# A change to a kernel

A Trainium2 kernel in raw Bass. Each change is traced through the code before it is run; then its result is given, and at the end why.

## The inputs

From the reference program:

~~~python
D_MODEL = 1024
BATCH = 1
SEQ = 256
DEPTH = 2
MOBA_HEADS = 8
HEAD_DIM = 64
MOBA_BLOCK = 256
MOBA_TOPK = 3
MOBA_Q_CHUNK = 16
MLA_HEADS = 8
MLA_Q_LORA = 384
MLA_KV_LORA = 256
MLA_NOPE = 64
MLA_ROPE = 32
MLA_V = 64
ROPE_THETA = 10000.0
DIFF_HEADS = 4
DIFF_QK = 64
DIFF_V = 2 * DIFF_QK
PLE_DIM = 256
Q_BLOCK = 128
NORM_EPS = 1e-5
NEG = -1e30
MOBA_W = MOBA_HEADS * HEAD_DIM
MLA_W = MLA_HEADS * MLA_V
DIFF_W = DIFF_HEADS * DIFF_V
DIFF_QK_W = DIFF_HEADS * 2 * DIFF_QK
IN_SIZES = (MOBA_W, MOBA_W, MOBA_W, MOBA_W,
            MLA_Q_LORA, MLA_KV_LORA, MLA_ROPE, MLA_W,
            DIFF_QK_W, DIFF_QK_W, DIFF_W, DIFF_W)
IN_WIDTH = sum(IN_SIZES)
N_BRANCH = 3
ALPHA = (2 * DEPTH) ** 0.25
BETA = (8 * DEPTH) ** -0.25
D_MIX = D_MODEL
GROUP_DIM = 64
W_A = D_MIX // 4
W_SSD = D_MIX // 2
W_CONF = D_MIX - W_A - W_SSD
A_CONV = 3
SSD_HEAD_DIM = 64
SSD_HEADS = W_SSD // SSD_HEAD_DIM
SSD_GROUPS = 2
SSD_STATE = 128
SSD_CONV = 4
SSD_CHUNK = 128
CONF_KERNEL = 31
def setup_inputs(seed=0):
    out = dict(first_inputs(seed))
    for name, value in second_inputs(seed + 1).items():
        if name != "x":
            out[name + "_2"] = value
    return out
def setup_inputs(seed=0):
    import zlib
    import numpy as np
    out = dict(_drawn_inputs(seed))
    spreads = {}
    factors = {'mla_q_norm_g': 8.0,
     'mla_kv_norm_g': 8.0,
     'diff_lambda': 2.862,
     'diff_subln_g': 8.0,
     'b_merge': 8.0,
     'conf_ln_g_2': 4.339,
     'conf_ln_b_2': 5.741,
     'norm_final_2': 8.107,
     'conv_ssd_b_2': 3.349,
     'ssd_norm_w_2': 3.432,
     'norm_ffn_2': 2.703}
    for name, (base, spread) in spreads.items():
        noise = np.random.default_rng([zlib.crc32(name.encode()), seed]).standard_normal(out[name].shape)
        drawn = base * np.exp(spread * noise) if base else spread * noise
        out[name] = __import__('jax').numpy.asarray(drawn.astype(out[name].dtype))
    for name, factor in factors.items():
        out[name] = (out[name] * factor).astype(out[name].dtype)
    return out
~~~

## The kernel

This version passes the check below. Parts that the changes do not touch are left out, as marked.

~~~python
from contextlib import ExitStack
import numpy as np
import concourse.bass as bass
from concourse import mybir
F32 = mybir.dt.float32
ACT = mybir.ActivationFunctionType
ALU = mybir.AluOpType
AX = mybir.AxisListType
P = 128
S = 256
TT = S // P
D = 1024
DT = D // P
LAYERS = 2
HEADS = 8
HD = 64
ROPE = 32
MLA_D = HD + ROPE
DIFF_HEADS = 4
ALPHA = (2 * LAYERS) ** 0.25
# ... lines 21 to 24 left out
FFE = 3584
# ... lines 26 to 31 left out
BANKS = 4
BANKS2 = 8
# ... lines 34 to 64 left out
    half = ROPE // 2
# ... lines 66 to 81 left out
class Signal:
    def __init__(self, handle, per=0):
        self.h, self.per = handle, per
# ... lines 85 to 96 stand in the diff
        return sum(o == self.owner[g] for o in self.owner[:g + 1])
    def count(self, owner):
# ... lines 99 to 114 stand in the diff
    ("aq0", "a"), ("aq1", "a"), ("ak0", "v"), ("ak1", "v"), ("av0", "a"), ("av1", "a"), ("A", 0),
    ("dq0", "a"), ("dq1", "a"), ("dk0", "v"), ("B", 0), ("dk1", "v"), ("V", 0), ("A", 1),
    ("dv0", "a"), ("dv1", "a"), ("B", 1), ("mc0", "a"), ("V", 1), ("A", 2),
# ... lines 118 to 122 left out
    ("cz0", "v"), ("cz1", "v"), ("V", 4), ("A", 5), ("dn0", "a"), ("dn1", "a"),
    ("mg0", "a"), ("mg1", "a"), ("B", 5), ("mg2", "a"), ("mg3", "a"), ("V", 5),
# ... lines 125 to 133 stand in the diff
    + [("w_in", c, 256, 8) for c in range(3232, 3232 + 1536, 256)]
    + [("w_in", 2048, 256, 8), ("w_in", 2304, 256, 8), ("w_in", 2560, 160, 8), ("w_in", 1536, 256, 8)]
    + [("w_uq", c, 192, 3) for c in range(0, 768, 192)] + [("w_ukv", 0, 1024, 2)]
    + [("w_in", c, 256, 8) for c in (1792, 2720, 2976, 4768, 5024)]
    + [x for n, w in enumerate(("w_a", "w_b", "w_c"))
# ... lines 139 to 157 left out
ORDER2 = ([("ms", "a"), ("gg", "a"), ("gv", "v"), ("xb0", "a"), ("xb1", "a"), ("dt", "v"), ("xb2", "a"), ("xb3", "a"),
# ... lines 159 to 169 left out
def build_kernel(nc, a, out):
    ctx = ExitStack()
    with ctx:
        def sb(name, shape, stack=ctx):
            return stack.enter_context(nc.sbuf_tensor(name, shape, F32))
        def sb_r(name, shape, stack=ctx):
            return stack.enter_context(nc.sbuf_tensor(name, shape, mybir.dt.float32r))
        def sem(name):
            return ctx.enter_context(nc.semaphore(name))
        def signal(name, per=0):
            return Signal(sem(name), per)
        bank = [ctx.enter_context(nc.psum_tensor(f"bank{i}", [P, 512], F32)) for i in range(8)]
        m0 = ExitStack()
        ring = sb("ring", [P, RING, SLOT], m0)
        whi = sb_r("weights_high", [P, 2, SLOT], m0)
        wlo = sb_r("weights_low", [P, 2, SLOT], m0)
        m0.close()
        ring_e = sb("ring_experts", [P, RING + 4, SLOT])
        cst = sb("cst", [P, C_END])
        xT = sb("xT", [P, DT, S])
        m0 = ExitStack()
        xh = sb_r("x_high", [P, DT, S], m0)
# ... lines 192 to 198 stand in the diff
        m1 = ExitStack()
        m0 = ExitStack()
        mh = sb_r("merged_high", [P, DT, S], m0)
        m0.close()
        aqk = sb("aqk", [P, 8, S], m1)
        dqk = sb("dqk", [P, 8, S], m1)
        m0 = ExitStack()
        ml = sb_r("merged_low", [P, DT, S], m0)
        m0.close()
# ... lines 208 to 211 left out
        qb = sb("qb", [P, HEADS, S], m1)
        kb = sb("kb", [P, HEADS, S], m1)
        mv = sb("mv", [P, TT, 512], m1)
        rot = sb("rot", [P, 2, 512], m1)
        m0 = ExitStack()
# ... lines 217 to 220 left out
        xl = sb_r("x_low", [P, DT, S], m1)
        m0 = ExitStack()
# ... lines 223 to 227 left out
        pleT = sb("pleT", [P, DT, S], m1)
        tmp = sb("tmp", [P, 2, 512], m1)
        rstd = sb("rstd", [P, 4, S], m1)
# ... lines 231 to 233 left out
        lam_p = sb("lam_p", [P, 2, HD], m1)
        lam = sb("lam", [P, 4], m1)
# ... lines 236 to 247 stand in the diff
        cat = sb("cat", [P, DT, S], m2)
        rs2 = sb("rs2", [P, 4, S], m2)
        q2 = sb("q2", [P, P2_END], m2)
        bc = q2[:, Q_BC:Q_BC + 16]
        m0 = ExitStack()
        yeh = sb_r("result_e_high", [P, D], m0)
        m0.close()
        hf = sb("hf", [P, 2, 2, S], m2)
        m0 = ExitStack()
# ... lines 257 to 283 left out
        m0 = ExitStack()
        hfh = sb_r("hidden_high", [P, 2, 2, S], m0)
        hfl = sb_r("hidden_low", [P, 2, 2, S], m0)
        m0.close()
# ... lines 288 to 291 left out
        yt = sb("yt", [P, 2, S], m3)
        hh = sb_r("h_high", [P, DT, S], m3)
# ... lines 294 to 300 stand in the diff
        put = sb_r("put", [P, S], m2)
        hd = sb("hd", [P, 512], m2)
        hdTh = sb_r("hidden_turned_high", [P, 4, P], m2)
# ... lines 304 to 309 stand in the diff
        ewl = sb_r("expert_weights_low", [P, SPLITS_E, SLOT], m2)
        m2.close()
# ... lines 312 to 327 left out
        def unit_wait(eng, n):
            eng.wait_ge(landed[n % RING].h, 16 * (n // RING + 1))
# ... lines 330 to 333 left out
        par_in = signal("params_landed", 16)
# ... lines 335 to 341 stand in the diff
                                    "probs_turned", "probsT_ready", "pv_full", "y_ready"))
# ... lines 343 to 350 left out
        mgd = signal("merged", 8)
        y_high, y_split = signal("branch_high", 3), signal("branch_low", 3)
# ... lines 353 to 359 stand in the diff
        vlink = signal("vector_step")
# ... lines 361 to 366 left out
        def views(b, n=2):
            return bank[b][:, :].rearrange("p (t s) -> p t s", t=n)
# ... lines 369 to 389 left out
        FFN_UNITS = ["gate", "up"] * 2 + ["down"] + ["gate", "up"] + ["down"] * 2
# ... lines 391 to 395 left out
        HS = FFE // 512
# ... lines 397 to 412 left out
        out_full, out_done = signal("out_rows_ready"), sem("out_written")
# ... lines 414 to 420 stand in the diff
            eng.wait_ge(e_used.h, turn * UNITS_E + s * 6 + (m + 1))
        @block.sync
        def _(sp):
# ... lines 424 to 426 left out
            for layer in range(LAYERS):
                for u, (name, c0, cols, k) in enumerate(UNITS1[layer]):
                    sp.wait_ge(*slot_freed(layer * N_UNITS1 + u))
                    src = {"p": "p", "w_a": "w_branch_a", "w_b": "w_branch_b", "w_c": "w_branch_c",
# ... lines 431 to 505 left out
        pad0, eps_set = sem("pads_cleared"), sem("eps_set")
# ... lines 507 to 514 left out
        put_full, put_ready = signal("gates_turned", 1), signal("gatesT_ready", 1)
        ye_high, ye_done = signal("result_e_high", 2), signal("result_e_out", 2)
        comb_full = signal("combine_full", 4)
        comb = signal("combined", 4)
        rt_top, rt_exp, rt_mask, rt_place, htok_full, htok_ready, htokl_ready, x_done = (
# ... lines 520 to 524 left out
        def _(pe):
# ... lines 526 to 597 left out
            def layer_body(layer):
                unit, splits = [0], [0]
                def turn_to(kind):
                    at = unit[0]
                    unit[0] += 1
                    u, before = TAKEN1[layer][at], TAKEN1[layer][at - 1]
# ... lines 604 to 611 left out
                def take_split(name, x=(xh, xl)):
# ... lines 613 to 615 left out
                    assert SPLIT1[q] == name
                    return q % 2, lo_done.at(layer, 2 * q + 1), x, full
# ... lines 618 to 624 stand in the diff
                    for t in range(2):
                        for kk in range(k):
# ... lines 627 to 630 left out
                    ins.then_inc(full.h, 1)
# ... lines 632 to 690 left out
                for name, who in ORDER1:
# ... lines 692 to 734 left out
                    elif name[:1] == "r":
                        if name == "rk":
                            G1.wait_drained(pe, layer, "mc2")
                            src, width = kr[0:MLA_D, :], S
                        else:
                            j = int(name[2])
                            G1.wait_drained(pe, layer, f"uq{j}")
                            src, width = qb[0:MLA_D, 2 * j:2 * j + 2, :], 2 * S
# ... lines 743 to 787 left out
                    elif name in ("lm", "lv"):
                        b = begin(name)
                        src, ready = (merged, r2_ready) if name == "lm" else (sq, ln_sq)
# ... lines 791 to 1041 left out
            def turn_places(turn, pair, buf, half):
                pe.wait_ge(picked.h, picked.at(pair, half + 1))
                pe.wait_ge(gates_in.h, gates_in.at(pair, half + 1))
                slots = slice(half * P, half * P + P)
                for t in range(TT):
                    pe.transpose(bank[5][:, t * P:(t + 1) * P], pick[:, buf, t, slots].bitcast(F32), ident)
                for t in range(TT):
                    ins = mm(bank[5][:, S:S + 2], pick[:, buf, t, slots].bitcast(F32), gsel[:, buf, t, :], t == 0,
                             t == TT - 1)
                ins.then_inc(put_full.h, 1)
# ... lines 1052 to 1102 left out
            def middle_step(turn, side, s):
                pe.wait_ge(mo_g.h, turn * HS + s + 2)
                project_e(turn, 10, 0, 0, side, s)
                turn_hidden(turn, s + 1)
                project_e(turn, 11, 1, 0, side, s)
                project_e(turn, 12, 0, 1, side, s)
                pe.wait_ge(hT_ready.h, turn * HS + s + 2)
                down_e(turn, 13, 1, s)
                project_e(turn, 14, 1, 1, side, s)
                down_e(turn, 15, 0, s)
            def expert(turn, pair, side, before=None, following=None, ahead=None):
                pe.wait_ge(mo_g.h, turn * HS + 1)
# ... lines 1115 to 1117 left out
                if before is not None:
                    pe.wait_ge(ye_done.h, ye_done.at(turn, 0))
                    pe.wait_ge(put_ready.h, put_ready.at(turn, 0))
                    combine(before, (0, 1, 2), (5, 6, 7))
                project_e(turn, 6, 0, 1, side)
                pe.wait_ge(hT_ready.h, turn * HS + 1)
                down_e(turn, 7, 1, first=True)
                project_e(turn, 8, 1, 1, side)
                if before is not None:
                    pe.wait_ge(comb.h, comb.at(before, 1))
                    combine(before, (3,), (5,))
                down_e(turn, 9, 0)
                if ahead is not None:
# ... lines 1131 to 1145 stand in the diff
                    pe.wait_ge(mo_g.h, turn * HS + HS)
                    project_e(turn, 40, 0, 0, following)
                    turn_hidden(turn, HS - 1)
                    project_e(turn, 41, 1, 0, following)
                    project_e(turn, 42, 0, 1, following)
                    pe.wait_ge(hT_ready.h, turn * HS + HS)
# ... lines 1152 to 1154 left out
                else:
                    turn_hidden(turn, HS - 1)
                    pe.wait_ge(hT_ready.h, turn * HS + HS)
                    down_e(turn, 40, 1)
                    down_e(turn, 41, 0)
            def finish(turn):
                pe.wait_ge(comb.h, comb.at(turn, 0))
                pe.wait_ge(ye_done.h, ye_done.at(turn, 2))
                pe.wait_ge(put_ready.h, put_ready.at(turn, 1))
# ... lines 1164 to 1172 left out
            with pe.Fori(0, OVER) as k:
                with pe.If(n_over > k):
                    pe.wait_ge(comb.h, comb.at(k + EXPERTS, 0))
# ... lines 1176 to 1186 left out
        def _(act):
            def fn(dst, src, func, **kw):
                return nc.scalar.activation(dst, src, func, **kw)
            def copy(dst, src, scale=1.0):
                return nc.scalar.activation(dst, src, ACT.Copy, scale=scale)
            def split(slot, landed_at, q_slot, free, halves=(0, 1), width=P):
                act.wait_ge(landed[slot].h, landed_at)
                for t in halves:
                    if free:
# ... lines 1196 to 1202 stand in the diff
                    if q >= 2:
                        turn, before = layer, SPLIT1[q - 2]
                    elif layer:
                        turn, before = layer - 1, SPLIT1[q - 2]
                    else:
                        return
                    if half_width(before) == S:
                        other = half_width((SPLIT1 + SPLIT1)[q]) != S
                        G1.wait_full(act, turn, before[:2] + str(int(before[2]) + (1 if other else t)))
                    elif half_width((SPLIT1 + SPLIT1)[q]) == S:
                        G1.wait_full(act, turn, before)
                    elif t == 0 and before[1] != "v":
                        act.wait_ge(used.h, layer * len(SPLIT1) + q - 1)
                    else:
                        G1.wait_full(act, turn, before)
                split(n % RING, 16 * (n // RING + 1), q % 2, free, halves, half_width((SPLIT1 + SPLIT1)[q]))
            def drain(layer, name, dst, scale=1.0, rows=slice(0, P)):
                b = G1.wait_full(act, layer, name)
                copy(dst, views(b)[rows], scale).then_inc(dr_a.h, 1)
            def drain_ple(layer, j):
                drain(layer, f"pl{j}", pleT[:, 2 * j:2 * j + 2, :])
            def inv_std(dst, src, e, log, at_log):
                fn(dst, src, ACT.Ln, bias=eps[:, e:e + 1]).then_inc(log, 1)
                act.wait_ge(log, at_log)
                return fn(dst, dst, ACT.Exp, scale=-0.5)
            def drained_at(layer, name):
                return dr_a.at(layer, G1.nth(G1.index(name)))
# ... lines 1230 to 1236 left out
            def layer_body(layer):
# ... lines 1238 to 1252 left out
                def take_y(n):
# ... lines 1254 to 1256 left out
                    copy(y[:, t0:t0 + 2, :], views(7)).then_inc(y_ready.h, 1)
                def after(name, halves=(0, 1)):
                    split1(layer, SPLIT1.index(name) + 2, halves)
                def gate_tanh(name, k):
# ... lines 1261 to 1263 left out
                    fn(tmp[:, k % 2, :], bank[b][:, :], ACT.Tanh, scale=0.5).then_inc(z_tanh.h, 1)
                def branch_high(n, c):
# ... lines 1266 to 1274 stand in the diff
                    b = G1.wait_full(act, layer, f"mg{j}")
                    if j >= 4:
                        G1.wait_drained(act, layer, f"b{'abc'[j // 4 - 1]}{j % 4}")
                    for t in range(2):
                        ins = fn(gates[:, 2 * (j % 4) + t, :], views(b)[:, t, :], ACT.Tanh, scale=0.5,
                                 bias=par2[:, 2 * j + t:2 * j + t + 1])
                    ins.then_inc(dr_a.h, 1)
                scale = HD ** -0.5
                split1(layer, 1)
                after("aq0")
                drain(layer, "aq0", aqk[:, 0:2, :], scale)
                after("aq1")
                drain(layer, "aq1", aqk[:, 2:4, :], scale)
# ... lines 1288 to 1290 left out
                drain(layer, "av0", av[:, :, 0:S])
                after("av1")
                drain(layer, "av1", av[:, :, S:512])
                after("dq0", (0,))
                exps(0)
                after("dq0", (1,))
                drain(layer, "dq0", dqk[:, 0:2, :], scale)
                after("dq1")
                drain(layer, "dq1", dqk[:, 2:4, :], scale)
                act.wait_ge(lamp.h, lamp.at(layer, 1))
                fn(lam[:, 0:2], lam[:, 0:2], ACT.Exp).then_inc(lame.h, 1)
                after("dk0")
# ... lines 1303 to 1311 stand in the diff
                take_turned(1)
                def latent(i):
                    b = G1.wait_full(act, layer, f"mc{i}")
                    copy(cq[:, 2 * i:2 * i + 2, :], views(b))
                    fn(gates[:, 2 * i:2 * i + 2, :], views(b), ACT.Square).then_inc(dr_a.h, 1)
                after("mc0")
# ... lines 1318 to 1325 left out
                copy(kr[HD:MLA_D, :], views(b)[HD:MLA_D, 1, :]).then_inc(dr_a.h, 1)
                take_turned(2)
                b = G1.wait_full(act, layer, "ms")
                inv_std(rstd[:, 0:2, :], views(b), 1, dr_a.h, drained_at(layer, "ms")).then_inc(ms_std.h, 1)
# ... lines 1330 to 1332 left out
                for j in range(4):
                    drain(layer, f"uq{j}", qb[0:MLA_D, 2 * j:2 * j + 2, :], MLA_D ** -0.5, slice(0, MLA_D))
                for j in range(4):
                    drain(layer, f"kn{j}", kb[0:HD, 2 * j:2 * j + 2, :], 1.0, slice(0, HD))
# ... lines 1337 to 1358 left out
                for n in range(2):
                    b = G1.wait_full(act, layer, f"dn{n}")
                    fn(rstd[:, 2 * n:2 * n + 2, :], views(b), ACT.Ln, bias=eps[:, 0:1]).then_inc(dr_a.h, 1)
                G1.wait_drained(act, layer, "dn1")
                fn(rstd[:, :, :], rstd[:, :, :], ACT.Exp, scale=-0.5).then_inc(dn_std.h, 1)
# ... lines 1364 to 1374 left out
                after("ba0")
                branch_high(3, 1)
                after("ba2")
                for j in range(4, 8):
                    merge_gate(j)
                after("bb0")
                after("bb2")
# ... lines 1382 to 1411 stand in the diff
                    if j < 3:
                        act.wait_ge(centred.h, centred.at(layer, j + 1))
                    else:
                        G1.wait_drained(act, layer, "lm")
# ... lines 1416 to 1422 stand in the diff
                for t in range(DT):
                    act.wait_ge(normed.h, normed.at(layer, t + 1))
                    fn(xT[:, t, :], r1[:, t, :], ACT.Identity, bias=par[:, P_LB + t:P_LB + t + 1]).then_inc(
                        x_ready.h, 1)
                    if ahead and t == 3:
                        drain_ple(layer + 1, 0)
                    if not ahead and t % 2 and t > 1:
# ... lines 1430 to 1445 left out
            def high2(m, name, halves=(0, 1)):
                i = m * SPLITS_M + SPLIT2.index(name)
                before = SPLIT2[SPLIT2.index(name) - 2]
# ... lines 1449 to 1582 left out
            def high_loop(jj, k):
                g = FFN_HEAD + 2 + k
                before = FFN_UNITS[:g - 1]
                def free(t):
                    if t == 0:
                        act.wait_ge(used.h, jj * 6 + (first_splits + len(SPLIT2) + g - 1))
                    elif before[-1] == "down":
                        act.wait_ge(ff_down.h, jj * 2 + before.count("down"))
                    else:
                        act.wait_ge(ff_full.h, jj * 4 + (len(before) - before.count("down")))
# ... lines 1593 to 1603 left out
            def high(turn, m, s=0):
# ... lines 1605 to 1607 left out
                copy(ewh[:, m % SPLITS_E, :], ring_e[:, slot_e(m), :]).then_inc(eh_done.h, 1)
            for m in range(3):
# ... lines 1610 to 1617 stand in the diff
                    act.wait_ge(xg_full.h, xg_full.at(pair, 2 * part + n + 1))
                    k = 4 * part + 2 * n
                    copy(xgh[buf][:, k:k + 2, :], views(b)).then_inc(xg_ready.h, 1)
            def tanh(turn, q, m, s=0):
                unit_used(act, turn, m, s)
                fn(ta[:, 0], views(0), ACT.Tanh, scale=0.5).then_inc(mo_t.h, 1)
            def turned(turn, q):
                act.wait_ge(hT_full.h, turn * HS + (q + 1))
                copy(hdTh[:, :, :], views(2, 4)).then_inc(hT_high.h, 1)
            def result(turn, m):
                unit_used(act, turn, m)
                act.wait_ge(put_ready.h, put_ready.at(turn, 1))
                for n in range(2):
                    fn(yeh[:, n * 512:n * 512 + 512], bank[3 + n][:, :], ACT.Identity, scale=gcol[:, 0:1]).then_inc(
                        ye_high.h, 1)
            def first_step(turn):
                high(turn, 3)
                tanh(turn, 0, 1)
                for m in (4, 5, 6):
                    high(turn, m)
            def middle_step(turn, s):
                turned(turn, s + 1)
                high(turn, 13, s)
                tanh(turn, s + 2, 11, s)
                for m in range(14, 19):
                    high(turn, m, s)
            def expert(turn, half, before=None, last=False, ahead=None):
                if before is not None:
                    result(before, UNITS_E + 3)
                turned(turn, 0)
                high(turn, 7)
                tanh(turn, 1, 5)
                for m in range(8, 13):
# ... lines 1651 to 1666 stand in the diff
                    tanh(turn, HS - 1, 35)
                    for m in range(38, UNITS_E):
                        high(turn, m)
                    turned(turn, HS - 1)
                    result(turn, UNITS_E - 1)
            def gathered_first(pair):
                gathered(pair, 0, 0)
                gathered(pair, 1, 0, (4, 5))
# ... lines 1675 to 1691 left out
        def _(dve):
            link_at = [0, 0]
            def tt_(dst, x, z, op):
                return nc.vector.tensor_tensor(dst, x, z, op)
# ... lines 1696 to 1699 left out
            def stt(dst, x, s1, z, op0, op1):
                return nc.vector.scalar_tensor_tensor(out=dst, in0=x, scalar=s1, in1=z, op0=op0, op1=op1)
            turn = [0]
            def link(ins):
                link_at[0] += 1
                ins.then_inc(vlink.h, 1)
                dve.wait_ge(vlink.h, vlink.at(turn[0], link_at[0]))
            def layer_body(layer):
                def drain(name, dst):
                    b = G1.wait_full(dve, layer, name)
                    nc.vector.tensor_copy(dst, views(b)).then_inc(dr_v.h, 1)
# ... lines 1711 to 1738 left out
                def silu2(name, i, k):
                    b = G1.wait_full(dve, layer, name)
                    dve.wait_ge(z_tanh.h, z_tanh.at(layer, k + 1))
                    stt(zs[:, 2 * k:2 * k + 2, :], tmp[:, i, :].rearrange("p (t s) -> p t s", t=2), 1.0,
                        views(b), ALU.add, ALU.mult).then_inc(dr_v.h, 1)
                def gate(c):
                    stt(y[:, 4 * c:4 * c + 4, :], zs[:, 4 * c:4 * c + 4, :], 0.5, y[:, 4 * c:4 * c + 4, :],
                        ALU.mult, ALU.mult).then_inc(gated.h, 1)
                def branch_low(n, c):
# ... lines 1748 to 1757 stand in the diff
                    tt_(xl[:, pair, :], xT[:, pair, :], xh[:, pair, :].bitcast(F32), ALU.subtract).then_inc(
                        xl_ready.h, 1)
                for i in range(4):
                    dve.wait_ge(x_ready.h, x_ready.at(layer, 2 * i + 2))
                    nc.vector.tensor_copy(xh[:, 2 * i:2 * i + 2, :], xT[:, 2 * i:2 * i + 2, :]).then_inc(
# ... lines 1763 to 1765 left out
                drain("ak0", aqk[:, 4:6, :])
                drain("ak1", aqk[:, 6:8, :])
# ... lines 1768 to 1771 left out
                lv = par[:, P_LQK:P1_END].rearrange("p (a b d) -> p a b d", b=2, d=HD)
                link(tt_(lam_p[:, :, :], lv[:, :, 0, :], lv[:, :, 1, :], ALU.mult))
                nc.vector.tensor_reduce(lam[:, 0:2], lam_p[:, :, :], AX.X, ALU.add).then_inc(lamp.h, 1)
                drain("dk0", dqk[:, 4:6, :])
# ... lines 1776 to 1778 left out
                drain("dk1", dqk[:, 6:8, :])
# ... lines 1780 to 1788 left out
                def rope(name, dst, j):
# ... lines 1790 to 1792 left out
                    def table(c):
# ... lines 1794 to 1801 left out
                for j in range(4):
                    rope(f"rq{j}", qb[HD:MLA_D, 2 * j:2 * j + 2, :], j + 1).then_inc(rope_q.h, 1)
                for t in range(TT):
                    b = G1.wait_full(dve, layer, f"mv{t}")
                    nc.vector.tensor_copy(mv[:, t, :], bank[b][:, :]).then_inc(dr_v.h, 1)
# ... lines 1807 to 1818 left out
                link(stt(y[:, 8:12, :], y[:, 8:12, :], par2[:, 24:25], rstd[:, :, :], ALU.mult, ALU.mult))
# ... lines 1820 to 1824 left out
                for c, br in enumerate("abc"):
                    for j in range(4):
# ... lines 1827 to 1833 stand in the diff
                        u = tmp[:, j % 2, :].rearrange("p (t s) -> p t s", t=2)
                        stt(u, g, 1.0, views(b), ALU.add, ALU.mult).then_inc(dr_v.h, 1)
                        G1.wait_drained(dve, layer, f"b{br}{j}")
                        if c == 2:
# ... lines 1838 to 1860 stand in the diff
                    tt_(r1[:, pair, :], merged[:, pair, :], views(b)[:, 0:1, :].broadcast_to([P, 2, S]),
                        ALU.subtract).then_inc((centred if j < 3 else dr_v).h, 1)
                dve.wait_ge(ln_std.h, ln_std.at(layer, 1))
                for t in range(DT):
                    stt(r1[:, t, :], r1[:, t, :], par[:, P_LG + t:P_LG + t + 1], rstd[:, 0, :],
# ... lines 1866 to 1868 left out
            def low_part(k, n):
                dve.wait_ge(hh_ready.h, hh_ready.at(k, n + 1))
                pair = slice(2 * n, 2 * n + 2)
                tt_(hl[:, pair, :], h[:, pair, :], hh[:, pair, :].bitcast(F32), ALU.subtract).then_inc(
                    hl_ready.h, 1)
            def low2(i, t):
                n = first_units + split_at2[i]
                dve.wait_ge(hi_done.h, 2 * (first_splits + i) + t + 1)
                tt_(half_of(wlo[:, i % 2, :], t), half_of(ring[:, n % RING, :], t),
                    half_of(whi[:, i % 2, :], t).bitcast(F32), ALU.subtract).then_inc(lo_done.h, 1)
            def mixer(m):
                def drain(name):
                    return G2.wait_full(dve, m, name)
# ... lines 1882 to 2169 left out
            def middle_step(turn, s):
                turned_low(turn, s + 1)
                low(turn, 13, s)
                silu_gate(turn, s + 2)
                low(turn, 14, s)
                low(turn, 15, s)
                low(turn, 16, s)
                times_up(turn, s + 2, 14, s)
                low(turn, 17, s)
                low(turn, 18, s)
# ... lines 2180 to 2251 left out
            with dve.Fori(0, OVER) as k:
                with dve.If(n_over > k):
# ... lines 2254 to 2265 left out
                    dve.wait_ge(comb.h, comb.at(turn2, 4))
# ... lines 2267 to 2272 left out
                nc.vector.tensor_copy(h[:, 2 * n:2 * n + 2, :], views(n)).then_inc(out_full.h, 1)
        @block.gpsimd
# ... lines 2275 to 2280 stand in the diff
            nc.gpsimd.memset(ones[:, 3], 1.0 / P).then_inc(ones_set, 1)
            nc.gpsimd.memset(zeros[:, 0:256], 0.0).then_inc(w_free.h, RING)
            nc.gpsimd.memset(kr[0:HD, :], 0.0).then_inc(ones_set, 1)
            nc.gpsimd.memset(zeros[:, 256:512], 0.0).then_inc(ones_set, 1)
            def low(slot, q_slot, hi_at, width=P):
                for t in range(2):
                    pool.wait_ge(hi_done.h, hi_at + t)
                    nc.gpsimd.tensor_tensor(half_of(wlo[:, q_slot, :], t, width), half_of(ring[:, slot, :], t, width),
                                            half_of(whi[:, q_slot, :], t, width).bitcast(F32), ALU.subtract).then_inc(
# ... lines 2290 to 2330 left out
def kernel(**inputs):
# ... lines 2332 to 2334 left out
    table = constants()
# ... lines 2336 to 2342 left out
    last = np.broadcast_to(v["norm_final_2"][None], (LAYERS, D))
# ... lines 2344 to 2357 left out
~~~

## The check

Each version is built for the chip and then run in the instruction-level simulator with its race detector on. The run must end, and the outputs must be finite and agree with the reference within bounds. A version can fail by a data race, a semaphore race, a deadlock, NaN or inf, wrong values, a read of memory that it has not written, or a refusal by the build. The simulator fills memory that was never written with NaN and refuses most reads of bytes that still belong to an earlier tile.

## Change 1, to the kernel above

~~~diff
--- before.py
+++ after.py
@@ -85,12 +85,12 @@
     def at(self, turn, n):
         return turn * self.per + n
 class Groups:
-    def __init__(self, table, full, drained_a, drained_v, banks=BANKS):
-        self.banks = banks
+    def __init__(self, table, full, drained, banks=BANKS, own=None):
         self.names = [n for n, _ in table]
         self.owner = [o for _, o in table]
+        self.bank = [(own or {}).get(n, i % banks) for i, n in enumerate(self.names)]
         assert len(set(self.names)) == len(self.names)
-        self.full, self.drained = full, {"a": drained_a, "v": drained_v}
+        self.full, self.drained = full, drained
     def index(self, name):
         return self.names.index(name)
     def nth(self, g):
@@ -99,16 +99,17 @@
         return sum(o == owner for o in self.owner)
     def wait_full(self, eng, turn, name):
         eng.wait_ge(self.full.h, self.full.at(turn, self.index(name) + 1))
-        return self.index(name) % self.banks
+        return self.bank[self.index(name)]
     def wait_drained(self, eng, turn, name):
         g = self.index(name)
         s = self.drained[self.owner[g]]
         eng.wait_ge(s.h, s.at(turn, self.nth(g)))
     def wait_bank(self, eng, turn, name):
         g = self.index(name)
-        if g >= self.banks:
-            self.wait_drained(eng, turn, self.names[g - self.banks])
-        return g % self.banks
+        before = [i for i in range(g) if self.bank[i] == self.bank[g]]
+        if before:
+            self.wait_drained(eng, turn, self.names[before[-1]])
+        return self.bank[g]
 BATCHES = [("moba", 0), ("moba", 1), ("diff", 0), ("diff", 1), ("mla", 0), ("mla", 1)]
 ORDER1 = [
     ("pt", "a"), ("pl0", "a"), ("pl1", "a"), ("pl2", "a"), ("pl3", "a"),
@@ -125,9 +126,10 @@
 ] + [(f"ba{j}", "v") for j in range(4)] + [
     x for c, br in ((1, "b"), (2, "c"))
     for x in [(f"mg{4 * c + j}", "a") for j in range(4)] + [(f"b{br}{j}", "v") for j in range(4)]] + [
-    (f"ou{j}", "a") for j in range(4)] + [(f"pg{j}", "a") for j in range(4)] + [
+    (f"ou{j}", "r") for j in range(4)] + [(f"pg{j}", "v") for j in range(4)] + [
     ("lm", "v"), ("lv", "a")]
 STEPS = ("A", "B", "V")
+OWN1 = {"ou0": 0, "ou1": 1, "ou2": 2, "ou3": 3, "pg0": 4, "pg1": 5, "pg2": 6, "pg3": 7, "lm": 4, "lv": 5}
 PLE_UNITS = [("p", 0, 256, 2), ("w_ple", 0, 1024, 2)]
 REST1 = (
     [("w_in", c, 256, 8) for c in range(0, 1536, 256)]
@@ -192,7 +194,7 @@
         m0.close()
         sq = sb("sq", [P, DT, S])
         ones = sb("ones", [P, 4, P])
-        eps = sb("eps", [P, 2])
+        eps = sb("eps", [P, 3])
         zeros = ctx.enter_context(nc.sbuf_tensor("zeros", [P, 512], mybir.dt.bfloat16))
         ident = cst[:, C_IDENT:C_IDENT + P]
         ONES = {D: ones[:, 0], Q_LORA: ones[:, 1], KV_LORA: ones[:, 2], P: ones[:, 3]}
@@ -236,12 +238,12 @@
         par = sb("par", [P, P1_END], m1)
         par2 = sb("par2", [P, 32], m1)
         cn, merged = cq, dqk
-        r1, ou = qb, kb
+        r1 = qb
         peT = sc[:, :, :].rearrange("p m c -> p (m c)")[:, 0:2 * S].rearrange("p (k s) -> p k s", s=S)
         m1.close()
         m2 = ExitStack()
         m0 = ExitStack()
-        xgh1 = sb_r("gathered_high_b", [P, DT, S], m0)
+        htokh = sb_r("h_tokens_high", [P, TT, D], m0)
         htokl = sb_r("h_tokens_low", [P, TT, D], m0)
         m0.close()
         h = sb("h", [P, DT, S], m2)
@@ -294,7 +296,6 @@
         hl = sb_r("h_low", [P, DT, S], m3)
         diag = sb("conf_diagonals", [P, CONF_PE, 2, P], m3)
         m3.close()
-        htokh = sb_r("h_tokens_high", [P, TT, D], m2)
         pick = sb_r("pick", [P, 2, TT, S], m2)
         gsel = sb("gates_of_pair", [P, 2, TT, 2], m2)
         gcol = sb("gates_of_slots", [P, 2], m2)
@@ -304,6 +305,7 @@
         hdTl = sb_r("hidden_turned_low", [P, 4, P], m2)
         xgh0 = sb_r("gathered_high", [P, DT, S], m2)
         xgl0 = sb_r("gathered_low", [P, DT, S], m2)
+        xgh1 = sb_r("gathered_high_b", [P, DT, S], m2)
         xgl1 = sb_r("gathered_low_b", [P, DT, S], m2)
         xgh, xgl = (xgh0, xgh1), (xgl0, xgl1)
         ewh = sb_r("expert_weights_high", [P, SPLITS_E, SLOT], m2)
@@ -335,7 +337,8 @@
         full = signal("group_full", sum(n not in STEPS for n, _ in ORDER1))
         dr_a = signal("drained_by_scalar", sum(o == "a" for _, o in ORDER1))
         dr_v = signal("drained_by_vector", sum(o == "v" for _, o in ORDER1))
-        G1 = Groups([x for x in ORDER1 if x[0] not in STEPS], full, dr_a, dr_v)
+        r2_ready = signal("r_gated", 4)
+        G1 = Groups([x for x in ORDER1 if x[0] not in STEPS], full, {"a": dr_a, "v": dr_v, "r": r2_ready}, own=OWN1)
         nb = len(BATCHES)
         sc_full, sc_max, p_exp, p_ready, p_turned, pT_ready, pv_full, y_ready = (
             signal(n, nb) for n in ("scores_full", "scores_max", "probs_exp", "probs_ready",
@@ -353,7 +356,7 @@
         mh_ready, ml_ready = signal("merged_high_ready", 4), signal("merged_low_ready", 4)
         rh_ready, rl_ready = signal("r_high_ready", 4), signal("r_low_ready", 4)
         r_ready = signal("r_ready", 4)
-        r2_ready = signal("r_gated", 4)
+        g_tanh = signal("ple_gate_tanh", 4)
         ln_sq, ln_std, normed = (signal(n, k) for n, k in (
             ("ln_squares", 4), ("ln_std", 1), ("ln_scaled", DT)))
         centred = signal("ln_centred", 3)
@@ -414,7 +417,7 @@
         full2 = signal("group2_full", len(ORDER2))
         d2a = signal("drained2_by_scalar", sum(o == "a" for _, o in ORDER2))
         d2v = signal("drained2_by_vector", sum(o == "v" for _, o in ORDER2))
-        G2 = Groups(ORDER2, full2, d2a, d2v, BANKS2)
+        G2 = Groups(ORDER2, full2, {"a": d2a, "v": d2v}, BANKS2)
         rt_full = signal("router_full")
         over_ready = signal("over_list_ready")
         def unit_used(eng, turn, m, s=0):
@@ -618,7 +621,7 @@
                 def begin(name):
                     g = G1.index(name)
                     if g < BANKS and layer:
-                        G1.wait_drained(pe, layer - 1, [n for i, n in enumerate(G1.names) if i % BANKS == g][-1])
+                        G1.wait_drained(pe, layer - 1, [n for n, b in zip(G1.names, G1.bank) if b == g][-1])
                     return G1.wait_bank(pe, layer, name)
                 def project(name, w, x, k, m=P, wait_x=None):
                     b = begin(name)
@@ -1131,15 +1134,15 @@
                     if before is not None:
                         pe.wait_ge(comb.h, comb.at(before, 3))
                     gather(ahead, 0, ahead % 2)
-                if before is not None:
-                    pe.wait_ge(comb.h, comb.at(before, 4))
-                turn_places(turn, pair, *side)
                 if ahead is not None:
                     middle_step(turn, side, 0)
                     pe.wait_ge(xgl_ready.h, xgl_ready.at(ahead, 2))
                     gather(ahead, 1, ahead % 2)
                 with pe.Fori(0 if ahead is None else 1, HS - 2) as s:
                     middle_step(turn, side, s)
+                if before is not None:
+                    pe.wait_ge(comb.h, comb.at(before, 4))
+                turn_places(turn, pair, *side)
                 if following is not None:
                     if ahead is not None:
                         pe.wait_ge(xgl_ready.h, xgl_ready.at(ahead, 4))
@@ -1196,7 +1199,7 @@
                         free(t)
                     copy(half_of(whi[:, q_slot, :], t, width), half_of(ring[:, slot, :], t, width)).then_inc(
                         hi_done.h, 1)
-            act.wait_ge(eps_set, 2)
+            act.wait_ge(eps_set, 3)
             def split1(layer, q, halves=(0, 1)):
                 n = split_unit(layer, q)
                 def free(t):
@@ -1266,9 +1269,9 @@
                     part = slice(4 * c, 4 * c + 4)
                     act.wait_ge(gated.h, gated.at(layer, n))
                     copy(yh[:, part, :], y[:, part, :]).then_inc(y_high.h, 1)
-                def pair_high(dst, src, ready, n, done, j):
+                def pair_high(dst, b, ready, n, done, j):
                     act.wait_ge(ready.h, ready.at(layer, n))
-                    copy(dst[:, 2 * j:2 * j + 2, :], src[:, 2 * j:2 * j + 2, :]).then_inc(done.h, 1)
+                    copy(dst[:, 2 * j:2 * j + 2, :], views(b)).then_inc(done.h, 1)
                 def merge_gate(j):
                     if j:
                         after(f"mg{j}")
@@ -1303,9 +1306,8 @@
                 take_turned(0)
                 after("dk1")
                 take_y(0)
-                after("dv0", (0,))
                 exps(1)
-                after("dv0", (1,))
+                after("dv0")
                 drain(layer, "dv0", dv[:, :, 0:S])
                 after("dv1")
                 drain(layer, "dv1", dv[:, :, S:512])
@@ -1382,30 +1384,27 @@
                 for j in range(8, 12):
                     merge_gate(j)
                 after("bc0", (0,))
-                pair_high(mh, merged, mgd, 5, mh_ready, 0)
+                pair_high(mh, 4, mgd, 5, mh_ready, 0)
                 after("bc0", (1,))
-                pair_high(mh, merged, mgd, 6, mh_ready, 1)
+                pair_high(mh, 5, mgd, 6, mh_ready, 1)
                 after("bc2", (0,))
-                pair_high(mh, merged, mgd, 7, mh_ready, 2)
-                pair_high(mh, merged, mgd, 8, mh_ready, 3)
+                pair_high(mh, 6, mgd, 7, mh_ready, 2)
+                pair_high(mh, 7, mgd, 8, mh_ready, 3)
                 after("bc2", (1,))
                 for j in range(4):
                     if j:
                         after(f"ou{j - 1}", (1,))
                     if j < 3:
                         after(f"ou{j}", (0,))
-                    drain(layer, f"ou{j}", ou[:, 2 * j:2 * j + 2, :], 0.5)
                     if j:
-                        pair_high(xh, r1, r_ready, j, rh_ready, j - 1)
-                pair_high(xh, r1, r_ready, 4, rh_ready, 3)
+                        pair_high(xh, OWN1[f"ou{j - 1}"], r_ready, j, rh_ready, j - 1)
+                pair_high(xh, OWN1["ou3"], r_ready, 4, rh_ready, 3)
                 after("ou3")
                 for j in range(4):
                     if j < 2:
                         after(f"pg{j}")
                     b = G1.wait_full(act, layer, f"pg{j}")
-                    if j >= 2:
-                        act.wait_ge(r2_ready.h, r2_ready.at(layer, j - 1))
-                    fn(tmp[:, j % 2, :], bank[b][:, :], ACT.Tanh, scale=0.5).then_inc(dr_a.h, 1)
+                    fn(bank[b][:, :], bank[b][:, :], ACT.Tanh, scale=0.25).then_inc(g_tanh.h, 1)
                     if j == 2 or (j == 3 and layer == LAYERS - 1):
                         after(f"pg{j}")
                 for j in range(4):
@@ -1416,7 +1415,7 @@
                     fn(sq[:, 2 * j:2 * j + 2, :], r1[:, 2 * j:2 * j + 2, :], ACT.Square).then_inc(ln_sq.h, 1)
                 act.preload_act_table_set(LOG_EXP)
                 b = G1.wait_full(act, layer, "lv")
-                inv_std(rstd[:, 0, :], views(b)[:, 0, :], 0, dr_a.h, drained_at(layer, "lv")).then_inc(ln_std.h, 1)
+                inv_std(rstd[:, 0, :], views(b)[:, 0, :], 2, dr_a.h, drained_at(layer, "lv")).then_inc(ln_std.h, 1)
                 ahead = layer + 1 < LAYERS
                 if ahead:
                     drain(layer + 1, "pt", peT)
@@ -1610,8 +1609,8 @@
                 high(0, m)
             act.wait_ge(rt_top.h, 1)
             fn(lg[:, :, 6, 0:1], lg[:, :, 5, 0:1], ACT.Exp).then_inc(rt_exp.h, 1)
+            act.wait_ge(htok_full.h, 4)
             for n in range(4):
-                act.wait_ge(htok_full.h, n + 1)
                 copy(htokh[:, n // 2, (n % 2) * 512:(n % 2) * 512 + 512], bank[4 + n][:, :]).then_inc(htok_ready.h, 1)
             def gathered(pair, part, buf, banks=(6, 7)):
                 for n, b in enumerate(banks):
@@ -1651,16 +1650,16 @@
                     high(turn, m)
                 if ahead is not None:
                     gathered(ahead, 0, ahead % 2)
+                if ahead is not None:
+                    middle_step(turn, 0)
+                    gathered(ahead, 1, ahead % 2)
+                with act.Fori(0 if ahead is None else 1, HS - 3 if last else HS - 1) as s:
+                    middle_step(turn, s)
                 act.wait_ge(put_full.h, put_full.at(turn, 1))
                 if before is not None:
                     act.wait_ge(ye_done.h, ye_done.at(turn, 0))
                 copy(gcol[:, 0:1], bank[5][:, S + half:S + half + 1])
                 copy(put[:, :], bank[5][:, 0:S]).then_inc(put_ready.h, 1)
-                if ahead is not None:
-                    middle_step(turn, 0)
-                    gathered(ahead, 1, ahead % 2)
-                with act.Fori(0 if ahead is None else 1, HS - 3 if last else HS - 1) as s:
-                    middle_step(turn, s)
                 if last:
                     turned(turn, HS - 2)
                     high(turn, 37)
@@ -1748,10 +1747,10 @@
                     part = slice(4 * c, 4 * c + 4)
                     dve.wait_ge(y_high.h, y_high.at(layer, n))
                     tt_(yl[:, part, :], y[:, part, :], yh[:, part, :].bitcast(F32), ALU.subtract).then_inc(y_split.h, 1)
-                def pair_low(dst, src, high, ready, done, j):
+                def pair_low(dst, b, high, ready, done, j):
                     pair = slice(2 * j, 2 * j + 2)
                     dve.wait_ge(ready.h, ready.at(layer, j + 1))
-                    tt_(dst[:, pair, :], src[:, pair, :], high[:, pair, :].bitcast(F32), ALU.subtract).then_inc(done.h, 1)
+                    tt_(dst[:, pair, :], views(b), high[:, pair, :].bitcast(F32), ALU.subtract).then_inc(done.h, 1)
                 def x_low(i):
                     dve.wait_ge(xh_ready.h, xh_ready.at(layer, i + 1))
                     pair = slice(2 * i, 2 * i + 2)
@@ -1827,7 +1826,7 @@
                         b = G1.wait_full(dve, layer, f"b{br}{j}")
                         g = gates[:, 2 * j:2 * j + 2, :]
                         G1.wait_drained(dve, layer, f"mg{4 * c + j}")
-                        dst = merged[:, 2 * j:2 * j + 2, :]
+                        dst = views(4 + j)
                         if c == 0:
                             stt(dst, g, 1.0, views(b), ALU.add, ALU.mult).then_inc(dr_v.h, 1)
                             continue
@@ -1838,23 +1837,24 @@
                             dve.wait_ge(mgd.h, mgd.at(layer, j + 1))
                         tt_(dst, dst, u, ALU.add).then_inc(mgd.h, 1)
                         if c == 2 and j:
-                            pair_low(ml, merged, mh, mh_ready, ml_ready, j - 1)
+                            pair_low(ml, 3 + j, mh, mh_ready, ml_ready, j - 1)
                     if c == 0:
                         branch_low(3, 1)
-                pair_low(ml, merged, mh, mh_ready, ml_ready, 3)
+                pair_low(ml, 7, mh, mh_ready, ml_ready, 3)
                 for j in range(4):
-                    G1.wait_drained(dve, layer, f"ou{j}")
-                    stt(r1[:, 2 * j:2 * j + 2, :], xT[:, 2 * j:2 * j + 2, :], ALPHA, ou[:, 2 * j:2 * j + 2, :],
-                        ALU.mult, ALU.add).then_inc(r_ready.h, 1)
+                    b = G1.wait_full(dve, layer, f"ou{j}")
+                    stt(views(b), xT[:, 2 * j:2 * j + 2, :], 2 * ALPHA, views(b), ALU.mult, ALU.add).then_inc(
+                        r_ready.h, 1)
                     if j:
-                        pair_low(xl, r1, xh, rh_ready, rl_ready, j - 1)
-                pair_low(xl, r1, xh, rh_ready, rl_ready, 3)
+                        pair_low(xl, OWN1[f"ou{j - 1}"], xh, rh_ready, rl_ready, j - 1)
+                pair_low(xl, OWN1["ou3"], xh, rh_ready, rl_ready, 3)
                 for j in range(4):
+                    b = OWN1[f"pg{j}"]
+                    dve.wait_ge(g_tanh.h, g_tanh.at(layer, j + 1))
+                    u = tmp[:, j % 2, :].rearrange("p (t s) -> p t s", t=2)
+                    stt(u, views(b), 1.0, pleT[:, 2 * j:2 * j + 2, :], ALU.add, ALU.mult).then_inc(dr_v.h, 1)
                     G1.wait_drained(dve, layer, f"pg{j}")
-                    u = tmp[:, j % 2, :].rearrange("p (t s) -> p t s", t=2)
-                    link(stt(u, u, 1.0, pleT[:, 2 * j:2 * j + 2, :], ALU.add, ALU.mult))
-                    stt(merged[:, 2 * j:2 * j + 2, :], u, 0.5, r1[:, 2 * j:2 * j + 2, :], ALU.mult, ALU.add).then_inc(
-                        r2_ready.h, 1)
+                    tt_(merged[:, 2 * j:2 * j + 2, :], u, views(OWN1[f"ou{j}"]), ALU.add).then_inc(r2_ready.h, 1)
                 b = G1.wait_full(dve, layer, "lm")
                 for j in range(4):
                     pair = slice(2 * j, 2 * j + 2)
@@ -2275,6 +2275,7 @@
         def _(pool):
             nc.gpsimd.memset(eps[:, 0:1], 1e-5).then_inc(eps_set, 1)
             nc.gpsimd.memset(eps[:, 1:2], 1e-6).then_inc(eps_set, 1)
+            nc.gpsimd.memset(eps[:, 2:3], 4e-5).then_inc(eps_set, 1)
             nc.gpsimd.memset(ones[:, 0], 1.0 / D).then_inc(ones_set, 1)
             nc.gpsimd.memset(ones[:, 1], 1.0 / Q_LORA).then_inc(ones_set, 1)
             nc.gpsimd.memset(ones[:, 2], 1.0 / KV_LORA).then_inc(ones_set, 1)
~~~

### Trace

**Step 1, the hunks in order.**
- `Groups`: a per-name bank list, `wait_bank` by last occupant, a drained dict.
- `ORDER1`/`OWN1`: ou owned by "r" in banks 0-3, pg by "v" in banks 4-7, lm in 4, lv in 5.
- `eps` gains a third column, 4e-5; `eps_set` is awaited at 3.
- `ou` goes; `htokh` moves under `h`; `xgh1` moves next to `xgl1`, the same 2048 words.
- `r2_ready` becomes the "r" drain; `g_tanh` is new; G2 gets the dict; `begin` looks up banks by list.
- PE `expert`: `turn_places` and its `comb` wait move behind the middle loop.
- ACT: `pair_high` reads a bank; ou drains go; pg tanh in place; the `htok_full` wait is 4; `dv0` split merged.
- ACT `expert`: the `put_full` wait and both bank 5 copies move behind its middle loop.
- DVE: merged sums, ou and pg in PSUM; pool adds a memset.

**Step 2, group counts.** Does every drain still have its increments? Owner "a" loses eight names, and ACT loses four ou drains and four pg increments of `dr_a`. Owner "v" gains pg0-3, and `stt(u, views(b), 1.0, pleT...)` increments `dr_v` four times. "r" has four names and `r2_ready` has period 4, incremented once per j. The counts agree.

**Step 3, operands.** `stt(views(b), xT, 2 * ALPHA, views(b))` has one PSUM input, as do `tt_(dst, dst, u)`, `tt_(merged, u, views(ou))` and `pair_low`. The Trainium skill's PSUM page allows at most one PSUM tensor input to a VectorE instruction and fp32 writes to PSUM. The ACT tanh in place is fp32 too. All are legal.

**Step 4, banks 4-7 for merged.** Can ba0 write bank 4 while attention still uses it? `branch_low(3, 1)` after the first pass waits `y_high`, which waits `gated` 3, and no gate stands inside the printed loop, so the gate precedes it in the left-out lines. That gate needs the last y read from `views(7)`, behind V5. ACT reads bank 4 only after mgd 5, DVE is then on bank 5, and `pair_low` of bank 4 waits `mh_ready`. The bank is never touched by two engines at once there.
Does pg0 need a wait on bank 4, since `before` is empty? pg needs xh, so `rh_ready`, so `r_ready`, which DVE raises after `pair_low(ml, 7, ...)`. The data dependence orders it. lm waits pg0's `dr_v`, lv pg1's. In layer 1, banks 0-3 wait ou0-3 through `r2_ready`.

**Step 5, arithmetic.** The merged sum is doubled and the 0.5 of the ou drain is gone, so ou + 2·ALPHA·x is 2r. pg is then doubled; scale 0.25 gives the former tanh. u + 2r is twice the former value; its variance is four times as large, and eps 4e-5 is four times 1e-5. The normalised result is unchanged.

**Step 6, `tmp`.** u for j=2 overwrites `tmp[:, 0]` read by `tt_` at j=0. DVE has meanwhile waited `dr_v` of pg1, issued behind that read on a FIFO queue. Closed.

**Step 7, `htokh` over `h`.** The four copies now wait `htok_full` 4, so the transposes have finished reading `h`. Whether anything else, such as the work behind `x_done`, still reads `h` then lies in lines left out. This stays open and carries no finding.

**Step 8, the moved put in an ordinary expert.** HS = 3584 // 512 = 7. PE runs `middle_step` for s up to 4 (`Fori(..., HS - 2)`), then `turn_places`, then the following block. ACT runs s up to 5. At s=5 it does `turned(turn, 6)`, served by PE's `turn_hidden(turn, HS - 1)`, and the tanh of project 41. Both PE instructions stand behind `turn_places`, which waits on `comb`, `picked` and `gates_in`, none of them this put. ACT then meets `put_full`, already raised. PE asks for `put_ready` only in the next expert. No cycle here.

**Step 9, the moved put in the last expert.** ACT's loop ends at `HS - 3` = 4, so its last trip is s=3. That trip does `turned(turn, 4)`, `high(turn, 13, 3)`, `tanh(turn, 5, 11, 3)` and `high` of 14 to 18 at s=3. Next comes `act.wait_ge(put_full.h, put_full.at(turn, 1))`, and only behind it `turned(turn, HS - 2)` (q=5), `high(turn, 37)` and `tanh(turn, HS - 1, 35)`.
PE in the same expert still runs s=4 before `turn_places`:
- `mo_g` at turn·7 + 6 needs tanh index 5, which ACT did at s=3. It passes.
- `turn_hidden(turn, 5)` fills bank 2.
- `pe.wait_ge(hT_ready.h, turn * HS + s + 2)` asks for turn·7 + 6, the sixth turned block.

Who supplies the sixth? `turned` is called for 0 before the loop and for 1 to 4 at s=0 to 3: five blocks. The sixth is `turned(turn, 5)`, behind the put wait. Could DVE raise `hT_ready` without it? Its body is left out, but the low half is named `turned_low` and the high half signals `hT_high`.
A second dependence gives the same answer: `down_e(turn, 13, 1, s)` at s=4 uses unit 13 + 6·4 = 37, whose high part is the literal `high(turn, 37)`, also behind the wait.
So ACT waits for `put_full`, raised only by `turn_places`; PE reaches `turn_places` only after s=4; and s=4 needs ACT's q=5 and unit 37.

**Step 10, did the old order have this?** Formerly PE ran `turn_places` before any middle step and ACT waited before its loop, so the short ACT loop was harmless. The new positions match only where ACT's loop covers what PE's loop needs. With `last` it stops one trip short of PE's. The call passing `last=True` is in lines left out, but the branch exists for the expert with no following one, where PE takes `else: turn_hidden(turn, HS - 1)`.

**Step 11, weighing.** The PSUM rewrite of the first layers holds in the printed lines. The `h` alias is an open possibility. The cycle of step 9 holds on every schedule, since both queues are in program order and the waits are fixed. The forecast is that the run stops in the last expert, ACT on `put_full` and PE on `hT_ready`.

Verdict before the run: it deadlocks (chance of passing: 4 in 100).

### Result

The version deadlocked.

~~~text
DeadlockException: Deadlock detected!
simulate(): machine quiescent with 11 timeline(s) still parked — deadlock:
  Core 0: DVE waits for ACT, ACT waits for PE, PE waits for DVE.
  The program has branches, so an instruction said to be still to come may never run.
  Core 0: DVE is stuck at I-16956 (TensorTensor, kernel.py:1694): hiddenT_high (Sem214) is 54 and must be >= 55. ACT I-14471 (Activation, kernel.py:1194) would add 1, but comes 3 instructions after I-14467, where ACT is stuck; 5 more instructions would add to it.
  Core 0: ACT is stuck at I-14467 (EventSemaphore, just before kernel.py:1194): gates_turned (Sem221) is 7 and must be >= 8. PE I-11666 (Matmult, kernel.py:531) would add 1, but comes 45 instructions after I-11611, where PE is stuck; 1 more instruction would add to it.
  Core 0: PE is stuck at I-11611 (RegisterAlu, just before kernel.py:531): hiddenT_ready (Sem215) is 54 and must be >= 55. DVE I-16956 (TensorTensor, kernel.py:1694) would add 1, but DVE
~~~

## Trying a fix

Step 9 found this. At turn 7, ACT's put wait holds `gates_turned` at 7 of 8, while DVE (`hiddenT_high`) and PE (`hiddenT_ready`) stand at 54 of 55, with 7·7 + 6 = 55. The put must follow ACT's `last` tail, as in ordinary experts.

~~~diff
--- before.py
+++ after.py
@@ -1656,9 +1656,4 @@
                 with act.Fori(0 if ahead is None else 1, HS - 3 if last else HS - 1) as s:
                     middle_step(turn, s)
-                act.wait_ge(put_full.h, put_full.at(turn, 1))
-                if before is not None:
-                    act.wait_ge(ye_done.h, ye_done.at(turn, 0))
-                copy(gcol[:, 0:1], bank[5][:, S + half:S + half + 1])
-                copy(put[:, :], bank[5][:, 0:S]).then_inc(put_ready.h, 1)
                 if last:
                     turned(turn, HS - 2)
@@ -1668,4 +1663,10 @@
                         high(turn, m)
                     turned(turn, HS - 1)
+                act.wait_ge(put_full.h, put_full.at(turn, 1))
+                if before is not None:
+                    act.wait_ge(ye_done.h, ye_done.at(turn, 0))
+                copy(gcol[:, 0:1], bank[5][:, S + half:S + half + 1])
+                copy(put[:, :], bank[5][:, 0:S]).then_inc(put_ready.h, 1)
+                if last:
                     result(turn, UNITS_E - 1)
             def gathered_first(pair):
~~~

ACT now supplies block 5 and the unit splits before it waits for `put_full`, so PE can finish s=4 and reach `turn_places`. `turned(turn, HS - 1)` needs only PE's `turn_hidden`, which does not wait for the put. `result` still follows the copies, and `finish` still waits for `put_ready`. Every increment count stays. The remaining risk is a race or wrong values in the final or overflow experts, which the first run did not reach, including the new `h` alias. A pass is likely. Chance of passing: 85 in 100.

The patched version passed the check.

The run bears out the diagnosis: with the sixth turned block and the unit splits of the tail in front of the put wait, the program runs to its end. The patched version was not run on a chip. The patch cures the fault and undoes no part of the change. "The put must follow ACT's `last` tail" is too strict: PE's s=4 needs `turned(turn, HS - 2)`, `tanh(turn, HS - 1, 35)` and the high parts of units 37, 38 and 39, so the put could also stand between the loop of `high` and `turned(turn, HS - 1)`. It is also false that the first run did not reach the final expert: it stopped inside it, at turn 7. The copies into `htokh`, which lies over `h`, stand before the experts in ACT's queue, so that run had passed them as well.

## Why change 1 failed

Each queue meets its waits in program order, so a moved handshake is safe only if everything that the other engine needs from the waiting one, directly or through a third, before it reaches its own side of the handshake stands before the wait. That rule comes from the code. In the passing kernel both sides did the put before their middle loops, so ACT's shorter loop for `last` was harmless. A chip would likely hang too, since these are ordinary semaphore waits that nothing can satisfy (not run).

The trace in hindsight. Step 9 decided it, and its recounted values agree with the message. The link through DVE, which step 9 inferred from the names `turned_low` and `hT_high`, is confirmed by the message.

Step 4 rested on left-out lines for the gate before `branch_low(3, 1)`; step 10 says that the call with `last=True` is in left-out lines too, and the stop at turn 7, with the sixth turned block behind the put wait, fits that branch. Step 7's open doubt about `htokh` over `h` is settled for the check as run: the patched version leaves that placement alone and passes. The same pass covers the PSUM rewrite of steps 3 to 6, though no run tested those hunks alone. The pass does not settle the chip.

To carry over. When a handshake is moved behind loops on two engines, compare the trip counts in every variant, the last one included: where one engine's loop stops a trip short, check that no part of the peeled trip which the other engine needs before its own side stands behind the moved wait.
